# A change to a kernel

A Trainium2 kernel in raw Bass. Each change is traced through the code before it is run; then its result is given, and at the end why.

## The inputs

From the reference program:

~~~python
D_MODEL = 1024
BATCH = 1
SEQ = 512
DEPTH = 2
CHUNK = 64
Q_BLOCK = 128
HEAD_DIM = 64
N_HEADS_TOTAL = D_MODEL // HEAD_DIM
N_HEADS_B = N_HEADS_TOTAL // 4
N_HEADS_A = (N_HEADS_TOTAL - N_HEADS_B) // 2
N_HEADS_C = N_HEADS_TOTAL - N_HEADS_A - N_HEADS_B
DIFF_QK_DIM = HEAD_DIM // 2
DIFF_V_DIM = HEAD_DIM
WIDTH_A = N_HEADS_A * HEAD_DIM
WIDTH_B = N_HEADS_B * DIFF_V_DIM
WIDTH_C = N_HEADS_C * HEAD_DIM
B_QK_WIDTH = N_HEADS_B * 2 * DIFF_QK_DIM
D_MIX = WIDTH_A + WIDTH_B + WIDTH_C
IN_COLS = 3 * WIDTH_A + 2 * B_QK_WIDTH + WIDTH_B + 3 * WIDTH_C
LEFT_CHUNKS = 8
BAND = (LEFT_CHUNKS + 1) * CHUNK
REL_CLIP = 128
D_FF = 2816
NORM_EPS = 1e-6
NEG_INF = -1e30
FFN_RESIDUAL_WEIGHT = 0.5
N_META = 16
GROUP_HEAD_DIM = 64
D_MIX_2 = D_MODEL
ATTN_HEADS = 8
ATTN_HEAD_DIM = 64
D_ATTN = ATTN_HEADS * ATTN_HEAD_DIM
D_CONV = D_MIX_2 // 4
D_SC = D_MIX_2 - D_ATTN - D_CONV
CONV_KERNEL = 31
SC_KERNEL = 3
FFN_KERNEL = 3
RMS_EPS = 1e-6
LN_EPS = 1e-5
D_IN = sum(IN_SPLITS)
def setup_inputs(seed=0):
    out = dict(first_inputs(seed))
    for name, value in second_inputs(seed + 1).items():
        if name != "x":
            out[name + "_2"] = value
    return out
def setup_inputs(seed=0):
    import zlib
    import numpy as np
    out = dict(_drawn_inputs(seed))
    spreads = {}
    factors = {'diff_lambda_q1': 2.984,
     'diff_lambda_k1': 7.104,
     'a_dw_b_2': 4.28,
     'a_ln_g_2': 2.871,
     'a_ln_b_2': 8.0}
    for name, (base, spread) in spreads.items():
        noise = np.random.default_rng([zlib.crc32(name.encode()), seed]).standard_normal(out[name].shape)
        drawn = base * np.exp(spread * noise) if base else spread * noise
        out[name] = __import__('jax').numpy.asarray(drawn.astype(out[name].dtype))
    for name, factor in factors.items():
        out[name] = (out[name] * factor).astype(out[name].dtype)
    return out
~~~

## The kernel

This version passes the check below. Parts that the changes do not touch are left out, as marked.

~~~python
import math
from contextlib import ExitStack
import concourse.bass as bass
from concourse import mybir
F32 = mybir.dt.float32
F32R = mybir.dt.float32r
ALU = mybir.AluOpType
ACT = mybir.ActivationFunctionType
AX = mybir.AxisListType
P = 128
D = 1024
KD = D // P
FF = 2816
KF = FF // P
SEQ = 512
META = 16
LEAD = 4
LAYERS = 2
PAIR = 2 * P
QTM = (SEQ + META) // 2
# ... lines 21 to 25 left out
FFN_GRAN = UP_GRAN + DOWN_GRAN
# ... lines 27 to 57 left out
SPLIT2_DVE = 25
MIX2_GRAN = OUT2 + OUT_GRAN
TAPS = 31
QB = 5
# ... lines 62 to 66 left out
PAR_DWB, PAR_LNG, PAR_LNB, PAR_SUBLN, PAR_SCW = 176, 180, 184, 188, 190
# ... lines 68 to 76 left out
        self.tiles, self.tr = [], []
# ... lines 78 to 86 left out
        self.conv = conv
class Ffn:
    def __init__(self, gb, gb2, ev, hb, gate, up, upoff, down):
        self.gb, self.gb2, self.ev, self.hb = gb, gb2, ev, hb
# ... lines 91 to 95 left out
def schedule1():
    n = UNITS1
    steps = [Step() for s in range(n + LAG1 + 1)]
    for s, st in enumerate(steps):
        st.pv = []
# ... lines 101 to 107 left out
            st.pv = [s - LAG1 - 1]
            if st.pv[0] % 4 == 3:
                st.pairs = [st.pv[0] // 4]
# ... lines 111 to 122 stand in the diff
    return steps
def t_events1(steps):
    order = []
    for st in steps:
# ... lines 127 to 132 left out
    return {e: n for n, e in enumerate(order)}
# ... lines 134 to 150 left out
def schedule2():
    steps = [Step() for s in range(UNITS2 + 3)]
    items = [("h", g, hf, t) for g in range(8, PW2) for hf in range(2) for t in range(8)]
    for s, st in enumerate(steps):
        st.sc = s if s < UNITS2 else None
        st.tr = s - 2 if 2 <= s < UNITS2 + 2 else None
        st.pv = s - 3 if s >= 3 else None
        st.vt = s // QB if s % QB == 1 and s < UNITS2 else None
        st.sums = SUMS_STEP.get(s, (None, None, None))
        k = FILL2[s] if s < len(FILL2) else 0
        tiles, items = items[:k], items[k:]
        a, c = (k + 2) // 3, k - k // 3
        st.parts = [tiles[:a], tiles[a:c], tiles[c:]]
        st.pw = False
    assert not items
    steps[18].parts = [[("w", 0, 0), ("w", 0, 1)], [], [("w", 1, 0), ("w", 1, 1)]]
    steps[18].pw = True
    last = [("h", PW2 + 1, hf, t) for hf in range(2) for t in range(8)]
    steps[19].parts = [last[:6], last[6:11], last[11:]]
    steps[20].parts = [[], [("o", 0, 0)], [("o", 1, 0)]]
    steps[21].parts = [[], [("o", 0, 1), ("o", 1, 1)], [("o", 0, 6), ("o", 1, 6)]]
    steps[22].parts = [[("o", 0, 2), ("o", 1, 2)], [("o", 0, 4), ("o", 1, 4)], [("o", 0, 5), ("o", 1, 5)]]
    for st in steps:
        parts = [i for part in st.parts for i in part]
        st.halves = [(i[1], i[2]) for i in parts if i[0] == "h" and i[3] == 7]
        st.done = [g for g, hf in st.halves if hf == 1] + ([PW2] if ("w", 1, 1) in parts else [])
# ... lines 177 to 179 left out
    for st in steps:
# ... lines 181 to 188 left out
    return sum(k is not None for st in STEPS2[:step] for k in st.sums)
KIND = ["F1", "M1", "F1"] * LAYERS + ["M2", "F2"] * LAYERS
LAYER = [g // 3 for g in range(3 * LAYERS)] + [g // 2 for g in range(2 * LAYERS)]
# ... lines 192 to 194 left out
IN = [[(0, SEQ // 2), (SEQ // 2, SEQ // 2)] if k[1] == "1" else [(0, QTM), (QTM, QTM)] for k in KIND[:-1]]
# ... lines 196 to 207 left out
def pre(g, h):
    return 4 * g + h + 1
# ... lines 210 to 221 left out
def program(nc, I, out):
    with ExitStack() as ctx:
        def sb(name, shape, dt=F32):
# ... lines 225 to 227 left out
        TM = SEQ + META
        x = sb("x", [P, KD, TM])
        y = sb("y", [P, KD, TM])
        xhi, xlo = sb("xhi", [P, KD, TM], F32R), sb("xlo", [P, KD, TM], F32R)
        raw = [sb(f"raw{i}", [P, 1024]) for i in range(2)]
        whi = [sb(f"whi{i}", [P, 1024], F32R) for i in range(3)]
        wlo = [sb(f"wlo{i}", [P, 1024], F32R) for i in range(3)]
        SS = sb("S", [P, 6, TM + META])
        S = [SS[:, i, :] for i in range(6)]
# ... lines 237 to 239 left out
        ones = sb("ones", [P, SEQ])
        eps = sb("eps", [P, 1])
# ... lines 242 to 254 left out
        ps = ctx.enter_context(nc.psum_tensor("ps", [P, 8, 512], F32))
# ... lines 256 to 268 left out
        def ab(name, shape, dt=F32):
# ... lines 270 to 369 left out
            s.norm_sums = sem("norm_sums")
            s.norm_log = sem("norm_log")
# ... lines 372 to 378 left out
            s.y_summed = sem("y_summed")
# ... lines 380 to 431 left out
        CR = 2
        b1 = Stack(
            n=1, s=first_semaphores("b1",
                                    semaphores("b1")), T=SEQ, off=META, nh=1, TW=P, NT=4, GL=2 * FFN_GRAN + MIX1_GRAN,
            evf_layer=4 * UP_ITERS, conv=False)
        b2 = Stack(
            n=2, s=second_semaphores("b2", semaphores("b2")), T=TM, off=0, nh=2, TW=88, NT=6, GL=FFN_GRAN + MIX2_GRAN,
            evf_layer=2 * UP_ITERS, conv=True)
        last = Stack(
            n=2, s=b2.s, T=LEAD + SEQ, off=META - LEAD, nh=2, TW=b2.TW, NT=b2.NT, GL=b2.GL, evf_layer=b2.evf_layer,
            conv=True)
        def stack2(l):
            return last if l == LAYERS - 1 else b2
        def halves(b):
            return [(h * b.w, b.w) for h in range(b.nh)]
# ... lines 447 to 452 left out
        def load_raw(sp, b, g, slot, src, shape):
            sp.wait_ge(b.s.weights_split, g + 1)
            k, c = shape
            dst = raw[slot][:, 0:k * c].rearrange("p (k c) -> p k c", k=k)
            sp.dma_start(dst, src.rearrange("(k p) c -> p k c", p=P)).then_inc(b.s.weights_landed[slot], 16)
        def split_hi(act, b, g, g2, slot, n=1024, into=None):
            act.wait_ge(b.s.weights_landed[slot], 16 * g2 + 16)
            if into is None:
                act.wait_ge(b.s.granules_done, g + 1)
                into = whi[slot]
            act.activation(into[:, 0:n], raw[slot][:, 0:n], ACT.Copy).then_inc(b.s.weights_hi, 1)
        def split_lo(eng, b, g, slot, n=1024, handover=False, hi=None, lo=None):
            if handover:
                eng.wait_ge(b.s.weights_split, g + CR)
            eng.wait_ge(b.s.weights_hi, g + 1)
            hi, lo = (whi[slot], wlo[slot]) if hi is None else (hi, lo)
            eng.tensor_tensor(lo[:, 0:n], raw[slot][:, 0:n], hi[:, 0:n].bitcast(F32),
                              ALU.subtract).then_inc(b.s.weights_split, 1)
# ... lines 471 to 479 left out
        def home(g, m, q):
# ... lines 481 to 484 left out
            if m not in LATE[g] or (KIND[g][0] == "F" and q < 2):
                return whi[q % 2], wlo[q % 2]
            if KIND[g][0] == "F":
# ... lines 488 to 490 left out
            t = late1 if KIND[g] == "M1" else late2
            return t[:, 2 * j, :], t[:, 2 * j + 1, :]
        def obank(g, m, o):
            if KIND[g] == "M2":
                return 2 * (m % 2) + 4 * o
            return o if KIND[g] == "M1" and m == 0 else 4 * (m % 2) + 2 * o
        def sum_bank(g, what):
# ... lines 498 to 505 stand in the diff
        def xcols(g, h):
            t0, w = IN[g][h]
            return OFF[g] + t0, w
        def part_mm(pe, o, wh, wl, hi, lo, first, last):
            pe.matmul(o, wh, hi, start=first, stop=False)
            pe.matmul(o, wh, lo, start=False, stop=False)
            return pe.matmul(o, wl, hi, start=False, stop=last)
        def pe_post_sum(pe, g, h):
            t0, w = OUT[g][h]
            o = ps[:, sum_bank(g, "post 0") if h == 0 else sum_bank(g + 1, "post 1"), 0:w]
            if h == 0:
                pe.wait_ge(e.out_free, OUTS[g] + 3)
            pe.wait_ge(e.y_summed, ADDS[g + 1] - (2 if h == 0 and KIND[g][0] == "M" else 0))
            pe.matmul(o, ones[:, 0:P], acc[:, t0:t0 + w], start=True, stop=False)
            pe.wait_ge(e.y_squared, 8 * (g + 1) - (1 - h) * len(LATE[g]))
            pe.matmul(o, ones[:, 0:P], sq[0][:, t0:t0 + w], start=False, stop=False)
            pe.matmul(o, ones[:, 0:P], sq[1][:, t0:t0 + w], start=False, stop=True).then_inc(e.norm_sums, 1)
        def pe_pre_sum(pe, g, h):
            c0, w = xcols(g, h)
# ... lines 525 to 533 stand in the diff
            def tile(h, n, t):
                bank, wcol, c, start, stop = t
                t0, w = IN[g][h]
                ws = slice(wcol, wcol + P)
                return part_mm(pe, view(bank, h, not stop_any), whi[n][:, ws], wlo[n][:, ws], xhi[:, c, t0:t0 + w],
                               xlo[:, c, t0:t0 + w], start, stop)
            stop_any = any(t[4] for t in tiles[2])
            for h, (t0, w) in enumerate(IN[g]):
                pe.wait_ge(e.out_free, max(OUTS[g] - 1 + h, 0))
                for p in range(4):
                    now = [(n, t) for n in range(2) for t in tiles[n] if t[2] // 2 == p]
                    pe.wait_ge(e.x_hi, 8 * g + 4 * h + p + 1)
                    for n in range(2):
                        if h == 0 and any(n == i and t is tiles[n][0] for i, t in now):
                            pe.wait_ge(b.s.weights_split, gb + n + 1 + CR)
# ... lines 549 to 553 left out
                    for n, (bank, wcol, c, start, stop) in now:
                        ins = pe.matmul(view(bank, h), whi[n][:, wcol:wcol + P], xlo[:, c, t0:t0 + w],
                                        start=False, stop=stop)
                        if h == 1 and (bank, wcol, c, start, stop) == tiles[n][-1]:
                            ins.then_inc(b.s.granules_done, 1)
                    if h == 0 and p == 1 and g > 0:
                        pe_post_sum(pe, g - 1, 1)
                if h == 0:
                    pe.wait_ge(b.s.weights_split, gb + 2 + 1 + CR)
                    if g == 0:
                        pe.wait_ge(e.x_new, 7)
# ... lines 565 to 586 stand in the diff
            t0, w = OUT[g][h]
            act_norm(act, post(g, h), sum_bank(g, "post 0") if h == 0 else sum_bank(g + 1, "post 1"),
# ... lines 589 to 595 stand in the diff
            act.wait_ge(e.x_new, 8 * g + 4 * h + p + 1)
            for c in (2 * p, 2 * p + 1):
                ins = act.activation(xhi[:, c, t0:t0 + w], x[:, c, c0:c0 + w], ACT.Copy, scale=gain(col, LAYER[g], c))
            ins.then_inc(e.x_hi, 1)
        def act_x_square(act, g, h, p):
            c0, w = xcols(g, h)
            act.activation(y[:, 2 * p:2 * p + 2, c0:c0 + w], x[:, 2 * p:2 * p + 2, c0:c0 + w],
                           ACT.Square).then_inc(e.x_squared, 1)
        def dve_x_lo(dve, g, col, h, p):
            t0, w = IN[g][h]
            c0, _ = xcols(g, h)
# ... lines 607 to 613 left out
        def dve_x_sum(dve, g, h, ch):
            c0, w = xcols(g, h)
            dve.wait_ge(e.x_squared, 8 * g + 4 * h + 4)
            for n in (4, 2):
                a = y[:, 0:n, c0:c0 + w]
                ch(dve.tensor_tensor(a, a, y[:, n:2 * n, c0:c0 + w], ALU.add))
                ch.wait()
            dve.tensor_tensor(y[:, 0, c0:c0 + w], y[:, 0, c0:c0 + w], y[:, 1, c0:c0 + w],
                              ALU.add).then_inc(e.x_summed, 1)
        def pool_y(pool, b, g):
            def add(dst, src):
                pool.tensor_tensor(dst, dst, src, ALU.add).then_inc(e.y_summed, 1)
# ... lines 626 to 642 left out
        def act_yevac(act, b, g, m, post_col):
            for o in range(2):
# ... lines 645 to 647 left out
                dst = acc if c == 0 else sq[c % 2]
                act.activation(tview(b, dst[:, 0:b.T]), pview(b, obank(g, m, o)),
                               ACT.Square).then_inc(e.y_squared, 1)
            for o in range(2):
                c = 2 * m + o
                ins = act.activation(tview(b, y[:, c, OFF[g]:OFF[g] + b.T]), pview(b, obank(g, m, o)), ACT.Copy,
                                     scale=gain(post_col, LAYER[g], c))
            ins.then_inc(e.out_free, 1)
        def act_ypart(act, b, g, gb, nq, m, h, post_col):
# ... lines 657 to 660 left out
            else:
                act.wait_ge(b.s.granules_done, gb + nq * (m + 1) + CR)
# ... lines 663 to 670 left out
            for o in range(2):
                c = 2 * m + o
                ins = act.activation(y[:, c, y0:y0 + w], ps[:, b0 + o * step, 0:w], ACT.Copy,
                                     scale=gain(post_col, LAYER[g], c))
            ins.then_inc(e.out_free, 1)
        def dve_edge(dve, g, ch, factor, nxt, third=None):
            for h in range(2):
                t0, w = OUT[g][h]
                c0, _ = ycols(g, h)
# ... lines 680 to 688 left out
                for p in range(4):
                    x2 = x[:, 2 * p:2 * p + 2, c0:c0 + w]
# ... lines 691 to 695 left out
                        third()
                    if nxt is not None and p > 0:
                        dve_x_lo(dve, g + 1, nxt, h, p - 1)
# ... lines 699 to 706 stand in the diff
            for i, n_ in enumerate(P1):
                sp.dma_start(prow[0][16 * i:16 * i + 16, :], rows(n_)).then_inc(s_ld[0], 16)
            load_raw(sp, b, f.gb(0) + 1, 1, up_rows(0, 1), (4, PAIR))
# ... lines 710 to 712 left out
            for i, n_ in enumerate(["diff_lambda_q1", "diff_lambda_k1", "diff_lambda_q2", "diff_lambda_k2"]):
# ... lines 714 to 720 left out
        def sp_ffn(sp, b, l, f, first=False):
            def up_rows(i, q):
                W = f.gate if q < 2 else f.up
                return W[bass.ds(l * D + (q % 2) * 512, 512), bass.ds(i * PAIR + f.upoff * (q // 2), PAIR)]
# ... lines 725 to 729 left out
            if first:
                sp.wait_ge(s_revd, 16)
                b0 = rev_dram[0:1, P - 1:P]
                src = bass.AP(tensor=b0.tensor, offset=b0.offset, ap=[[640, 12], [-1, P], [1, SEQ]])
                sp.dma_start(tbias_dram, src).then_inc(s_tbias, 16)
            for m in range(DOWN_PAIRS):
# ... lines 736 to 742 stand in the diff
            if first:
# ... lines 744 to 749 stand in the diff
                    if apart:
                        for h, (t0, w) in enumerate(IN[0]):
                            ins = part_mm(pe, ps[:, bank + h, 0:w], whi[q % 2][:, wcol:wcol + P],
                                          wlo[q % 2][:, wcol:wcol + P], xhi[:, k, t0:t0 + w], xlo[:, k, t0:t0 + w],
                                          False, kk == 3)
                        continue
                    ins = tile_mm(pe, b, bank, q % 2, wcol,
                                  xhi[:, k, :], xlo[:, k, :], first and kk == 0, not first and kk == 3)
            ins.then_inc(b.s.granules_done, 1)
        def pe_out(pe, b, g, gb, qs, hi, lo, ready=None, second=None, begun=0):
            nq = len(qs)
            for m in range(begun, LATE[g][0]):
# ... lines 762 to 765 left out
                for q, kn in enumerate(qs):
                    pe.wait_ge(b.s.weights_split, gb + nq * m + q + 1 + CR)
# ... lines 768 to 774 left out
                    ins.then_inc(b.s.granules_done, 1)
            pe_late(pe, b, g, gb, [range(4 * q, 4 * q + kn) for q, kn in enumerate(qs)], hi, lo)
        def pe_late(pe, b, g, gb, qs, hi, lo):
            nq = len(qs)
            whole = 2 if KIND[g][0] == "F" else 0
            def tile(h, m, q, k, o):
                t0, w = OUT[g][h]
                wcol = (k % 4) * PAIR + o * P
                wh, wl = home(g, m, q)
                return part_mm(pe, ps[:, obank(g, m, o) + h, 0:w], wh[:, wcol:wcol + P], wl[:, wcol:wcol + P],
                               hi[:, k, t0:t0 + w], lo[:, k, t0:t0 + w], q == 0 and k == qs[0][0],
                               q == nq - 1 and k == qs[-1][-1])
            for q in range(whole):
# ... lines 788 to 790 left out
                pe.wait_ge(b.s.weights_split, gb + nq * m + q + 1 + CR)
# ... lines 792 to 795 left out
                ins.then_inc(b.s.granules_done, 1)
            for h in range(2):
                n = 0
                for m in LATE[g]:
                    if h == 0 and not whole:
                        pe.wait_ge(e.out_free, OUTS[g] + m - 1)
                    for q in range(whole, nq):
                        if h == 0:
                            pe.wait_ge(b.s.weights_split, gb + nq * m + q + 1 + CR)
# ... lines 805 to 810 left out
                        if h == 1:
                            ins.then_inc(b.s.granules_done, 1)
                    if h == 0:
                        ins.then_inc(e.part_done, 1)
        def pe_ffn(pe, b, g, f):
# ... lines 816 to 826 stand in the diff
            pe.wait_ge(b.s.hidden_free, f.ev(l) + 2 * UP_ITERS - 1 + CR)
            pe_out(pe, b, g, f.gb(l) + UP_GRAN, DOWN_Q, hhi, hlo,
                   lambda k: pe.wait_ge(b.s.hidden_lo, f.hb(l) + k + 1),
                   lambda: pe.wait_ge(b.s.hidden_free, f.ev(l) + 2 * UP_ITERS + CR))
        def act_ffn(act, b, g, f):
            l = LAYER[g]
# ... lines 833 to 835 left out
            def first_tap(i, up):
                for o in range(2):
                    act.wait_ge(b.s.up_in, 2 * f.hb(l) + 4 * i + 2 * up + o + 1)
                    act.activation(S[2 + 2 * up + o][:, 0:b.T], S[o][:, 2:2 + b.T], ACT.Copy,
                                   scale=tap(l, 2, 2 * i + o, up)).then_inc(b.s.last_tap, 1)
# ... lines 841 to 873 left out
        def out_hi(act, b, g, gb, gb2, qs, j):
# ... lines 875 to 881 left out
            if KIND[g][0] == "F":
                act.wait_ge(b.s.granules_done, gb + nq * late + {0: -1, 1: 0, 2: 1, 3: 1, 4: 2, 5: 2}[q] + CR)
            elif m == 1:
                act.wait_ge(b.s.granules_done, gb - (1 - q) + CR)
            elif m == late and q == 0:
                act.wait_ge(b.s.pv_done, (LAYER[g] + 1) * (UNITS1 if b.n == 1 else UNITS2))
            split_hi(act, b, gb + j, gb2 + j // 2, j % 2, n, into)
        def act_out(act, b, g, gb, gb2, qs, first=2):
# ... lines 890 to 894 left out
            def next_hi(j):
                if g + 1 < NSTAGES:
                    if j < 2:
                        act.wait_ge(b.s.granules_done, gb + nq * DOWN_PAIRS - 6 + j + 1 + CR)
                    first_hi(act, g + 1, j)
            for j in range(nq * late):
# ... lines 901 to 911 left out
                if j % nq == nq - 1:
                    act.wait_ge(b.s.granules_done, gb + j + 1 + CR)
# ... lines 914 to 947 left out
        def first_hi(act, g, j):
            b = b1 if KIND[g][1] == "1" else b2
            gb, gb2 = GB[KIND_AT[g]], GB2[KIND_AT[g]]
            split_hi(act, b, gb(LAYER[g]) + j, gb2(LAYER[g]) + j // 2, j % 2, into=whi[j])
# ... lines 952 to 962 stand in the diff
                                      ALU.mult).then_inc(b.s.up_in, 1)
                dve.wait_ge(b.s.up_in, 2 * f.hb(l) + 4 * i + 2 * up + 2)
                dve.sem_inc(b.s.hidden_free, 1)
# ... lines 966 to 979 left out
            def gate(i):
                dve.wait_ge(b.s.granules_done, gb + 4 * i + 2 + CR)
# ... lines 982 to 988 left out
            def up(i):
                dve.wait_ge(b.s.granules_done, gb + 4 * i + 4 + CR)
# ... lines 991 to 1004 left out
                lo_split(i + 1, 2)
# ... lines 1006 to 1009 left out
                for o in range(2):
                    dve.wait_ge(b.s.hidden_hi, f.hb(l) + 2 * i + o + 1)
                    h = bass.ds(2 * i + o, 1)
# ... lines 1013 to 1019 stand in the diff
                    ch(dve.memset(S[o][:, 0:2], 0.0))
            gate(0)
            lo_split(1, 0)
            lo_split(1, 1)
# ... lines 1024 to 1026 left out
            per = 6 if b.conv else 2
            with dve.Fori(1, UP_ITERS) as i:
                base, n0 = ch.base, ch.n
                ch.base = base + (i - 1) * per
                lo_split(i, 3)
# ... lines 1032 to 1038 left out
        def dve_out(dve, b, g, gb, qs, ch, first=2):
# ... lines 1040 to 1043 left out
            if KIND[g][1] == "1" and g + 1 < NSTAGES and KIND[g + 1][1] == "2":
                dve.wait_ge(b1.s.weights_split, LAYERS * b1.GL + CR)
                dve.sem_inc(b2.s.weights_split, CR)
# ... lines 1047 to 1054 left out
        def act_first(act):
# ... lines 1056 to 1064 left out
            act.sem_inc(b1.s.weights_landed[0], 16)
            act.activation(whi[2][:, :], raw2[:, :], ACT.Copy).then_inc(b1.s.weights_hi, 1)
# ... lines 1067 to 1083 left out
        mgb = lambda l: l * b1.GL + FFN_GRAN
# ... lines 1085 to 1087 left out
        def sp_mix1(sp, l):
            b = b1
            for p in range(8):
                for j in range(3):
                    g = 3 * p + j
                    src = win1[bass.ds(l * D, D), QKV1[p][j]:QKV1[p][j] + P]
                    load_raw(sp, b, mgb(l) + g, g % 2, src, (8, P))
                if p == 1:
                    sp.wait_ge(e.norm_sums, pre(3 * l + 1, 1))
# ... lines 1097 to 1102 left out
        def sp_wout(sp, b, l, gb, W):
            for m in range(DOWN_PAIRS):
                for q in range(2):
                    src = W[bass.ds(l * D + q * 512, 512), m * PAIR:(m + 1) * PAIR]
# ... lines 1107 to 1114 left out
        def pe_mix1(pe, l):
            b, s = b1, b1.s
            sub = l * 3 + 1
            U = l * UNITS1
            TE = l * len(TEV1)
            def gtile(g, t):
                if t == 0:
                    pe.wait_ge(s.weights_split, mgb(l) + g + 1 + CR)
# ... lines 1123 to 1125 left out
                if t == 7:
                    ins.then_inc(s.granules_done, 1)
            def otile(g, t):
                q = g - 24
                o, kk = (t // 4, t % 4) if q == 0 else (t % 2, t // 2)
                if t == 0:
                    pe.wait_ge(s.weights_split, mgb(l) + g + 1 + CR)
# ... lines 1133 to 1142 left out
                if t == 7:
                    ins.then_inc(s.granules_done, 1)
            def fill(tiles):
                for g, t in tiles:
                    (gtile if g < 24 else otile)(g, t)
# ... lines 1148 to 1194 left out
            def norm_sums(c):
# ... lines 1196 to 1200 left out
                pe_constants(pe)
            pe_first(pe, b, sub, mgb(l), [[(gbank1(g), t * P, t, t == 0, t == 7) for t in range(8)] for g in range(3)])
            for st in STEPS1:
# ... lines 1204 to 1211 stand in the diff
                    fill(st.parts[0])
                for u in st.pv:
                    pv(u)
                for u in st.tr:
                    ptrans(u, 1)
                if st.sc != 0:
                    fill(st.parts[1])
                if st.extra is not None:
                    norm_sums(0)
# ... lines 1221 to 1229 left out
        def act_mix1(act, l):
            b, s = b1, b1.s
            sub = l * 3 + 1
# ... lines 1233 to 1256 left out
            def exps(u):
# ... lines 1258 to 1267 left out
                for h in range(2):
                    act.wait_ge(s.max_done, l * MAX1 + 12 + 2 * (u - 12) + h + 1)
                    for m in range(2):
                        ins = act.activation(m1.w[u % 3][:, 2 * m + h, 0:n], ps[:, sbank(u, h, m), 0:n], ACT.Exp,
                                             bias=m1.nmax[u % 3][:, 2 * h + m:2 * h + m + 1],
# ... lines 1273 to 1276 left out
            def sigmoids(u):
# ... lines 1278 to 1283 left out
                act.activation(w[:, 2:4, 0:n], S_, ACT.Sigmoid, scale=-1.0).then_inc(s.exp_done, 1)
# ... lines 1285 to 1289 left out
            for n_step, st in enumerate(STEPS1):
# ... lines 1291 to 1313 left out
                if st.extra is not None:
                    for c in range(2):
                        act.wait_ge(s.transposed, TE + TEV1["x", c] + 1)
                        act.activation(m1.rb[:, c, :], ps[:, 2, :], ACT.Ln, bias=eps[:, :],
                                       scale=1.0 / 64).then_inc(s.transposed_out, 1)
                    act.wait_ge(s.transposed_out, TE + TEV1["x", 1] + 2)
                    act.activation(m1.rb[:, :, :], m1.rb[:, :, :], ACT.Exp, scale=-0.5).then_inc(s.b_act_steps, 1)
                if n_step == B_NORM + 2:
                    act.wait_ge(s.b_scaled, l + 1)
                    for c in range(2):
                        ins = act.activation(m1.ohi[:, 3 + c, :], m1.ob[:, c, :], ACT.Copy,
                                             scale=par[:, bass.ds(l + PAR_SUBLN, 1)])
                    ins.then_inc(s.b_hi, 1)
            act_out(act, b, sub, mgb(l) + 24, mgb2(l) + 12, OUT_Q)
        def dve_mix1(dve, l, ch):
            b, s = b1, b1.s
            sub = l * 3 + 1
            U = l * UNITS1
            TE = l * len(TEV1)
            def evac(g):
                p, j = divmod(g, 3)
                dve.wait_ge(s.granules_done, mgb(l) + g + 1 + CR)
                dst = (m1.q, m1.k, m1.vt)[j][p % 2]
# ... lines 1337 to 1339 left out
            dve.wait_ge(e.norm_made, pre(sub, 1))
# ... lines 1341 to 1416 left out
            for n_step, st in enumerate(STEPS1):
# ... lines 1418 to 1436 left out
                if n_step == B_NORM + 3:
                    dve.wait_ge(s.b_scaled, l + 1)
                    dve.wait_ge(s.b_hi, l + 1)
                    dve.scalar_tensor_tensor(out=m1.olo[:, 3:5, :], in0=m1.ob[:, :, :],
                                             scalar=par[:, bass.ds(l + PAR_SUBLN, 1)],
                                             in1=m1.ohi[:, 3:5, :].bitcast(F32), op0=ALU.mult,
# ... lines 1443 to 1450 stand in the diff
            ev=lambda l: l * b2.evf_layer, hb=lambda l: l * KF,
            gate=I["ffn_w_up_2"].rearrange("l d f -> (l d) f"), up=I["ffn_w_up_2"].rearrange("l d f -> (l d) f"),
            upoff=FF, down=I["ffn_w_down_2"].rearrange("l f d -> (l f) d"))
        g2b = lambda l: l * b2.GL
        g2b2 = lambda l: l * (b2.GL // 2)
# ... lines 1456 to 1459 left out
        def sp_mix2(sp, l):
            for g in range(OUT2):
# ... lines 1462 to 1464 left out
                c0 = COLS2[col2(g)]
                row = l * D if c0 else l * KD * P
                load_raw(sp, b2, g2b(l) + g, g % 2, win2[bass.ds(row, D), c0:c0 + P], (8, P))
            for m in range(DOWN_PAIRS):
                for j, q in enumerate(OUT2_ORDER):
                    src = wout2[bass.ds(l * D + q * 512, 512), m * PAIR:(m + 1) * PAIR]
                    load_raw(sp, b2, g2b(l) + OUT2 + 2 * m + j, j, src, (4, PAIR))
        def n_of(g):
            return 512 if g == PW2 else 1024
        def gbank(g):
            return {2: 4, 3: 6}.get(g, 2 if g < 8 and g % 2 == 0 else 0)
# ... lines 1476 to 1487 left out
        def pe_mix2(pe, l):
            b, s = b2, b2.s
            sub = 3 * LAYERS + 2 * l
# ... lines 1491 to 1493 left out
            def gtile(g, t):
                if t == 0:
                    pe.wait_ge(s.weights_split, g2b(l) + g + 1 + CR)
# ... lines 1497 to 1499 left out
                if t == 7:
                    ins.then_inc(s.granules_done, 1)
            def htile(g, hf, t):
                if t == 0:
                    if hf == 0:
                        pe.wait_ge(s.weights_split, g2b(l) + g + 1 + CR)
# ... lines 1506 to 1517 left out
                if t == 7:
                    ins.then_inc(s.half_done if hf == 0 else s.granules_done, 1)
            def wtile(o, k):
                if k == 0 and o == 0:
                    pe.wait_ge(s.weights_split, g2b(l) + PW2 + 1 + CR)
# ... lines 1523 to 1527 left out
                if k == 1:
                    ins.then_inc(s.granules_done if o else s.pw_done, 1)
# ... lines 1530 to 1534 left out
            def otile(o, k):
                if o == 0:
                    pe.wait_ge(s.weights_split, g2b(l) + OUT2 + OUT2_ORDER.index(k // 4) + 1 + CR)
# ... lines 1538 to 1543 left out
            def scores(u):
# ... lines 1545 to 1552 left out
                parts = [(0, min(n, SEQ), 0)] + ([(SEQ, n, 1)] if n > SEQ else [])
# ... lines 1554 to 1581 left out
            def ptrans(u, h, n_step):
# ... lines 1583 to 1586 left out
                if h == 0:
                    bank, c0 = tail_bank(qb)
# ... lines 1589 to 1595 left out
            def pv(u):
# ... lines 1597 to 1602 left out
                c0 = P * max(qb - 1, 0)
# ... lines 1604 to 1610 left out
            def sums(k, n_step):
# ... lines 1612 to 1625 left out
                for bank, (t0, w) in zip((SUMS_BANK, SUMS_BANK + 1), halves(b)):
                    for j, src in enumerate(srcs):
                        ins = pe.matmul(ps[:, bank, 0:w], mat[:, 0:P], src[:, t0:t0 + w],
                                        start=(j == 0), stop=(j == len(srcs) - 1))
                ins.then_inc(s.sums_done, 1)
            def fill(items):
# ... lines 1632 to 1646 stand in the diff
                    ptrans(st.tr, 0, n_step)
                if st.sc is not None:
                    scores(st.sc)
                fill(st.parts[0])
# ... lines 1651 to 1656 left out
                fill(st.parts[1])
# ... lines 1658 to 1667 left out
            ins.then_inc(s.granules_done, 1)
            pe.wait_ge(s.weights_split, g2b(l) + OUT2 + 2 + 1 + CR)
# ... lines 1670 to 1678 left out
            ins.then_inc(s.granules_done, 2)
            pe.wait_ge(s.weights_split, g2b(l) + OUT2 + 3 + 1 + CR)
# ... lines 1681 to 1683 left out
            ins.then_inc(s.granules_done, 1)
            pe_late(pe, b, sub, g2b(l) + OUT2, [range(4 * q, 4 * q + 4) for q in OUT2_ORDER], m2.ohi, m2.olo)
        def act_mix2(act, l):
            b, s = b2, b2.s
            sub = 3 * LAYERS + 2 * l
# ... lines 1689 to 1700 left out
            act.activation(m2.e, m2.e, ACT.Exp, scale=-1.0).then_inc(s.forget_steps, 1)
            act.wait_ge(s.forget_steps, l * 3 + 2)
            act.activation(m2.e, m2.e, ACT.Ln, bias=1.0).then_inc(s.forget_steps, 1)
# ... lines 1704 to 1714 left out
            def transposed(v, h):
# ... lines 1716 to 1719 left out
                if h == 0:
                    src = ps[0:2 * META, 6, 0:P] if qb == QB - 1 else ps[0:2 * META, 2, 3 * P:4 * P]
# ... lines 1722 to 1733 left out
            def exps(u):
# ... lines 1735 to 1739 left out
                for h in range(2):
                    ins = act.activation(m2.w[u % 3][:, h, 0:n], sv(u)[:, h, :], ACT.Exp,
                                         bias=m2.nmax[u % 3][:, h:h + 1], scale=1.0,
                                         accum_out=m2.sums[u % 3][:, h:h + 1])
                ins.then_inc(s.exp_done, 1)
            def outputs(v):
                p, qb, t0, nq, n = unit2(v)
                if qb in (0, QB - 1):
                    act.wait_ge(s.pv_done, U + v + 1)
                    dst, src = (y[:, p, 0:META], ps[:, 3, 0:META]) if qb == 0 else (y[:, p, META:TM], ps[:, 3, :])
                    act.activation(dst, src, ACT.Copy).then_inc(s.o_hi_out, 1)
# ... lines 1751 to 1768 left out
            def inverse(k):
                if k is None or k == "mean":
                    return
                dst = (m2.lrs if k == "variance" else head_tile(k))[:, 0:TM]
                act.wait_ge(s.sums_done, XE + SUMS2.index(k) + 1)
                act.activation(tview(b, dst), pview(b, SUMS_BANK), ACT.Ln,
                               bias=lneps[:, :] if k == "variance" else eps[:, :],
                               scale=1.0 / 256 if k == "variance" else 1.0 / 64).then_inc(s.sums_read, 1)
                act.wait_ge(s.sums_read, XE + SUMS2.index(k) + 2)
                act.activation(dst, dst, ACT.Exp, scale=-0.5).then_inc(s.norm_made, 1)
            def hi(c):
                act.wait_ge(s.head_scaled, l * 8 + HEADS_ORDER.index(c) + 1)
                act.activation(m2.ohi[:, c, :], y[:, c, :], ACT.Copy,
                               scale=gain(PAR_HEADG, l, c)).then_inc(s.head_hi, 1)
# ... lines 1783 to 1834 left out
        def dve_mix2(dve, l, ch):
# ... lines 1836 to 1857 left out
            def evac(g):
# ... lines 1859 to 1862 left out
                dst = tview(b, target(g))
# ... lines 1864 to 1870 left out
            def evac_half(g, hf):
# ... lines 1872 to 1878 left out
                dst = target(g)[:, t0:t0 + w]
# ... lines 1880 to 1903 left out
            def depthwise(n):
                for t, c in DW_OPS[dw_at[0]:dw_at[0] + n]:
                    w = par[:, bass.ds(l * 2 * TAPS + (PAR_DW + 2 * t + c), 1)]
                    src, dst = apad[:, c, t:t + TM], aconv[:, c, :]
# ... lines 1908 to 1922 left out
            dve.wait_ge(e.norm_made, pre(sub, 1))
# ... lines 1924 to 1965 left out
            for n_step, st in enumerate(STEPS2):
# ... lines 1967 to 2004 left out
                if n_step in OUT_STEP:
                    j = OUT_STEP[n_step]
                    hi_, lo_ = home(sub, 1, j % 2)
                    split_lo(dve, b, g2b(l) + OUT2 + j, j % 2, hi=hi_, lo=lo_)
                for c in LO_STEP.get(n_step, ()):
                    lo(c)
            assert dw_at[0] >= len(DW_OPS)
            lo(7)
            mul(3)
# ... lines 2014 to 2021 stand in the diff
        GB = {"f1": f1.gb, "m1": mgb, "f2": f2.gb, "m2": g2b, "f": fg.gb}
        GB2 = {"f1": f1.gb2, "m1": mgb2, "f2": f2.gb2, "m2": g2b2, "f": fg.gb2}
        def rows(name):
# ... lines 2025 to 2029 left out
        PSIZE = [96, 106, 124, 88, 88, 88]
        PCOL = [0, 96, 202, 326, 414, 502]
# ... lines 2032 to 2049 left out
        def pool_setup(pool):
# ... lines 2051 to 2053 left out
            pool.wait_ge(b1.s.weights_split, 2 + CR)
            pool.wait_ge(b1.s.weights_hi, 3)
            pool.tensor_tensor(wlo[2][:, :], raw2[:, :], whi[2][:, :].bitcast(F32),
                               ALU.subtract).then_inc(b1.s.weights_split, 1)
# ... lines 2058 to 2081 left out
        def dve_setup(dve, ch):
            dve.memset(ones[:, :], 1.0).then_inc(s_ones, 1)
            dve.memset(eps[:, :], EPS).then_inc(s_ones, 1)
            dve.memset(lneps[:, :], LN_EPS).then_inc(s_ones, 1)
            dve.sem_inc(b1.s.weights_split, CR)
# ... lines 2087 to 2090 left out
            dve.sem_inc(b1.s.o_lo_out, 1)
            dve.wait_ge(s_ones, 3)
            def copies(h, ps_):
                for p in ps_:
                    dve.wait_ge(s_xt, 4 * h + p + 1)
                    c0, w = xcols(0, h)
# ... lines 2097 to 2104 left out
            split_lo(dve, b1, 1, 1, handover=True)
# ... lines 2106 to 2110 left out
                dve_x_lo(dve, 0, col, 1, p)
            dve.wait_ge(s_xt, 2 * 4 + 1)
            ch(dve.tensor_copy(x[:, :, 0:META], ps[:, 1, 0:KD * META].rearrange("p (k t) -> p k t", k=KD)))
# ... lines 2114 to 2121 stand in the diff
                              ALU.mult).then_inc(s_rev, 1)
            dve.wait_ge(s_ld[4], 64)
            for i in range(2):
# ... lines 2125 to 2141 left out
        def act_setup(act):
# ... lines 2143 to 2146 left out
            act.sem_inc(b2.s.sums_read, 1)
            act.sem_inc(b2.s.half_out, 1)
# ... lines 2149 to 2161 left out
        def pe_setup(pe):
            pe.sem_inc(b1.s.granules_done, CR)
            pe.sem_inc(b2.s.granules_done, CR)
# ... lines 2165 to 2185 left out
            for i in range(1, 6):
                n_ = PSIZE[i]
                c0 = PCOL[i] - PSIZE[0]
                pe.transpose(ps[:, 3, c0:c0 + n_], prow[i][0:n_, :], ident[0:n_, 0:n_]).then_inc(s_pt, 1)
# ... lines 2190 to 2290 left out
~~~

## The check

Each version is built for the chip and then run in the instruction-level simulator with its race detector on. The run must end, and the outputs must be finite and agree with the reference within bounds. A version can fail by a data race, a semaphore race, a deadlock, NaN or inf, wrong values, a read of memory that it has not written, or a refusal by the build. The simulator fills memory that was never written with NaN and refuses most reads of bytes that still belong to an earlier tile.

## Change 1, to the kernel above

~~~diff
--- before.py
+++ after.py
@@ -111,12 +111,13 @@
     for p in range(7):
         tiles = [(3 * p + 3 + j, t) for j in range(3) for t in range(8)]
         for i in range(4):
-            steps[4 * p + i].tiles = tiles[6 * i:6 * i + 6]
+            n = ([0, 8, 14, 19, 24] if p == 0 else [0, 6, 12, 18, 24])[i:i + 2]
+            steps[4 * p + i].tiles = tiles[n[0]:n[1]]
     tiles = OUT_TILES
     for i, k in enumerate(OUT_FILL):
         steps[28 + i].tiles, tiles = tiles[:k], tiles[k:]
     for st in steps:
-        st.parts = [st.tiles[0:2], st.tiles[2:4], st.tiles[4:6]]
+        st.parts = [st.tiles[0:2], st.tiles[2:4], st.tiles[4:]]
         st.done_in = [[g for g, t in part if t == 7] for part in st.parts]
         st.done = [g for part in st.done_in for g in part]
     steps[B_NORM].extra = "norm"
@@ -498,8 +499,11 @@
             if what == "post 0":
                 return 0
             n = {"post 1": 0, "pre 0": 1, "pre 1": 2}[what]
-            return {"F1": (1, 3, 1), "M1": (6, 4, 6), "M2": (6, 6, 7), "F2": (6, 6, 7), None: (4, 4, 4)}[
+            return {"F1": (1, 3, 1), "M1": (6, 4, 6), "M2": (1,), "F2": (1,), None: (4,)}[
                 KIND[g] if g < NSTAGES else None][n]
+        def spare(g, h):
+            w = IN[g][h][1]
+            return ps[:, 2 * h:2 * h + 2, w:w + w // 2]
         def ycols(g, h):
             t0, w = OUT[g][h]
             return OFF[g] + t0, w
@@ -525,9 +529,15 @@
             pe.wait_ge(e.x_summed, 2 * g + h + 1)
             if g > 0:
                 pe.wait_ge(e.norm_log, post(g - 1, 1))
-            pe.matmul(ps[:, sum_bank(g, f"pre {h}"), 0:w], ones[:, 0:P], y[:, 0, c0:c0 + w],
-                      start=True, stop=True).then_inc(e.norm_sums, 1)
-        def pe_first(pe, b, g, gb, tiles, rest=()):
+            if KIND[g][1] == "1":
+                pe.matmul(ps[:, sum_bank(g, f"pre {h}"), 0:w], ones[:, 0:P], y[:, 0, c0:c0 + w],
+                          start=True, stop=True).then_inc(e.norm_sums, 1)
+                return
+            for i in range(2):
+                ins = pe.matmul(spare(g, h)[:, i, :], ones[:, 0:P], y[:, 0, c0 + i * (w // 2):c0 + (i + 1) * (w // 2)],
+                                start=True, stop=True)
+            ins.then_inc(e.norm_sums, 1)
+        def pe_first(pe, b, g, gb, tiles):
             def view(bank, h, apart=False):
                 t0, w = IN[g][h]
                 return ps[:, bank, t0:t0 + w] if b.nh == 1 and not apart else ps[:, bank + h, 0:w]
@@ -565,22 +575,15 @@
                 half = len(tiles[2]) // 2
                 for t in tiles[2][:half]:
                     tile(h, 2, t)
-                if h == 1:
-                    pe_pre_sum(pe, g, 0)
                 for t in tiles[2][half:]:
                     ins = tile(h, 2, t)
-                if h == 1:
-                    pe_pre_sum(pe, g, 1)
-            for h in range(2):
-                if rest:
-                    pe.wait_ge(e.norm_log, pre(g, h))
-                for t in rest:
-                    ins = tile(h, 2, t)
             ins.then_inc(b.s.granules_done, 1)
+            pe_pre_sum(pe, g, 0)
         def act_norm(act, idx, bank, dst):
-            w = dst.shape[1]
             act.wait_ge(e.norm_sums, idx)
-            act.activation(dst, ps[:, bank, 0:w], ACT.Ln, bias=eps[:, :], scale=1.0 / D).then_inc(e.norm_log, 1)
+            src, log = (ps[:, bank, 0:dst.shape[1]], dst) if isinstance(bank, int) else (
+                bank, dst.rearrange("p (a t) -> p a t", a=2))
+            act.activation(log, src, ACT.Ln, bias=eps[:, :], scale=1.0 / D).then_inc(e.norm_log, 1)
             act.wait_ge(e.norm_log, idx)
             act.activation(dst, dst, ACT.Exp, scale=-0.5).then_inc(e.norm_made, 1)
         def act_post_norm(act, g, h):
@@ -589,7 +592,7 @@
                      bc[:, t0:t0 + w])
         def act_pre_norm(act, g, h):
             t0, w = IN[g][h]
-            act_norm(act, pre(g, h), sum_bank(g, f"pre {h}"), r[:, t0:t0 + w])
+            act_norm(act, pre(g, h), sum_bank(g, f"pre {h}") if KIND[g][1] == "1" else spare(g, h), r[:, t0:t0 + w])
         def act_x_hi(act, g, col, h, p):
             t0, w = IN[g][h]
             c0, _ = xcols(g, h)
@@ -699,8 +702,9 @@
                 if nxt is not None:
                     dve_x_lo(dve, g + 1, nxt, h, 3)
             if nxt is not None:
-                for h in range(2):
-                    dve_x_sum(dve, g + 1, h, ch)
+                dve_x_sum(dve, g + 1, 0, ch)
+                fourth_lo(dve, g + 1)
+                dve_x_sum(dve, g + 1, 1, ch)
         def sp_first(sp, b, f, up_rows):
             sp.dma_start(xin[:, 0:2, :], tokens[:, 0:2, :]).then_inc(s_ld[1], 16)
             load_raw(sp, b, f.gb(0), 0, up_rows(0, 0), (4, PAIR))
@@ -736,7 +740,7 @@
                 for q, k in enumerate(DOWN_Q):
                     src = f.down[bass.ds(l * FF + q * 512, k * P), m * PAIR:(m + 1) * PAIR]
                     load_raw(sp, b, f.gb(l) + UP_GRAN + 6 * m + q, q % 2, src, (k, PAIR))
-        def pe_up_granule(pe, b, l, f, i, q):
+        def pe_up_granule(pe, b, l, f, i, q, between=None):
             g = f.gb(l) + 4 * i + q
             pe.wait_ge(b.s.weights_split, g + 1 + CR)
             first = q % 2 == 0
@@ -744,6 +748,8 @@
                 pe.wait_ge(b.s.hidden_free, f.ev(l) + 2 * i + q // 2 + 1)
             apart = isinstance(i, int) and not b.conv
             for o in range(2):
+                if o == 1 and between is not None:
+                    between()
                 for kk in range(4):
                     k = 4 * (q % 2) + kk
                     bank, wcol = 4 * (q // 2) + 2 * o, kk * PAIR + o * P
@@ -816,11 +822,8 @@
             l = LAYER[g]
             tiles = [[(4 * (q // 2) + 2 * o, kk * PAIR + o * P, 4 * (q % 2) + kk, q % 2 + kk == 0, q == 1 and kk == 3)
                       for kk in range(4) for o in range(2)] for q in range(3)]
-            rest = []
-            if b.conv:
-                tiles[2], rest = tiles[2][0::2], tiles[2][1::2]
-            pe_first(pe, b, g, f.gb(l), tiles, rest)
-            pe_up_granule(pe, b, l, f, 0, 3)
+            pe_first(pe, b, g, f.gb(l), tiles)
+            pe_up_granule(pe, b, l, f, 0, 3, lambda: pe_pre_sum(pe, g, 1))
             with pe.Fori(1, UP_ITERS) as i:
                 for q in range(4):
                     pe_up_granule(pe, b, l, f, i, q)
@@ -952,11 +955,14 @@
         def first_lo(dve, g, j):
             b = b1 if KIND[g][1] == "1" else b2
             split_lo(dve, b, GB[KIND_AT[g]](LAYER[g]) + j, j % 2, hi=whi[j], lo=wlo[j])
+        def fourth_lo(dve, g):
+            b = b1 if KIND[g][1] == "1" else b2
+            split_lo(dve, b, GB[KIND_AT[g]](LAYER[g]) + 3, 1, handover=(g == 0))
         def dve_ffn(dve, b, g, f, ch):
             l = LAYER[g]
             gb = f.gb(l)
             def lo_split(i, q):
-                split_lo(dve, b, gb + 4 * i + q, q % 2, handover=(g == 0 and isinstance(i, int) and q == 3))
+                split_lo(dve, b, gb + 4 * i + q, q % 2)
             def conv(i, up):
                 for o in range(2):
                     dve.tensor_tensor(tview(b, S[o][:, 2:2 + b.T]), pview(b, 4 * up + 2 * o), tview(b, r[:, 0:b.T]),
@@ -1013,7 +1019,6 @@
                     dve.tensor_tensor(hlo[:, h, 0:b.T].rearrange("p a t -> p (a t)"), S[4 + o][:, 0:b.T],
                                       hhi[:, h, 0:b.T].rearrange("p a t -> p (a t)").bitcast(F32),
                                       ALU.subtract).then_inc(b.s.hidden_lo, 1)
-            lo_split(0, 3)
             dve.wait_ge(e.norm_made, pre(g, 1))
             if b.conv:
                 for o in range(2):
@@ -1204,8 +1209,9 @@
                 for u in st.tr:
                     ptrans(u, 0)
                 if st.sc == 0:
-                    for part in st.parts:
-                        fill(part)
+                    fill(st.tiles[:4])
+                    pe_pre_sum(pe, sub, 1)
+                    fill(st.tiles[4:])
                 if st.sc is not None:
                     scores(st.sc)
                 if st.sc != 0:
@@ -1443,8 +1449,8 @@
                                              op1=ALU.subtract).then_inc(s.b_lo, 1)
             dve_out(dve, b, sub, mgb(l) + 24, OUT_Q, ch)
         def pool_mix1(pool, l):
-            for g in range(3, 26):
-                split_lo(pool, b1, mgb(l) + g, g % 2, handover=(g == 3))
+            for g in range(4, 26):
+                split_lo(pool, b1, mgb(l) + g, g % 2, handover=(g == 4))
         fg = Ffn(
             gb=lambda l: l * b2.GL + MIX2_GRAN,
             gb2=lambda l: l * (b2.GL // 2) + MIX2_GRAN // 2,
@@ -1632,15 +1638,10 @@
                 for kind, *a in items:
                     {"h": htile, "w": wtile, "o": otile}[kind](*a)
             pe_first(pe, b, sub, g2b(l), [[(gbank(g), t * P, t, t == 0, t == 7) for t in range(8)] for g in range(3)])
-            pe.wait_ge(s.weights_split, g2b(l) + 3 + 1 + CR)
-            for h, (t0, w) in enumerate(halves(b)):
-                pe.wait_ge(e.norm_log, pre(sub, h))
+            for g in range(3, 8):
                 for t in range(8):
-                    ins = part_mm(pe, ps[:, gbank(3) + h, 0:w], whi[1][:, t * P:t * P + P], wlo[1][:, t * P:t * P + P],
-                                  xhi[:, t, t0:t0 + w], xlo[:, t, t0:t0 + w], t == 0, t == 7)
-            ins.then_inc(s.granules_done, 1)
-            for g in range(4, 8):
-                for t in range(8):
+                    if g == 3 and t == 4:
+                        pe_pre_sum(pe, sub, 1)
                     gtile(g, t)
             for n_step, st in enumerate(STEPS2):
                 if st.tr is not None:
@@ -2014,8 +2015,8 @@
             lo(3)
             dve_out(dve, b, sub, g2b(l) + OUT2, OUT_Q, ch, 4)
         def pool_mix2(pool, l):
-            for g in range(3, SPLIT2_DVE):
-                split_lo(pool, b2, g2b(l) + g, g % 2, n_of(g), handover=(g == 3))
+            for g in range(4, SPLIT2_DVE):
+                split_lo(pool, b2, g2b(l) + g, g % 2, n_of(g), handover=(g == 4))
         KIND_AT = ["f1", "m1", "f2"] * LAYERS + ["m2", "f"] * LAYERS
         PRE = {"f1": PAR_FF1PRE, "m1": PAR_MIXPRE, "f2": PAR_FF2PRE, "m2": PAR_MIXPRE2, "f": PAR_FFPRE2}
         POST = {"f1": PAR_FF1POST, "m1": PAR_MIXPOST, "f2": PAR_FF2POST, "m2": PAR_MIXPOST2, "f": PAR_FFPOST2}
@@ -2114,8 +2115,9 @@
             dve.wait_ge(s_pt, 6)
             dve.tensor_copy(par[:, PSIZE[0]:PCOL[5] + PSIZE[5]],
                             ps[:, 3, 0:PCOL[5] + PSIZE[5] - PSIZE[0]]).then_inc(s_pc, 1)
-            for h in range(2):
-                dve_x_sum(dve, 0, h, ch)
+            dve_x_sum(dve, 0, 0, ch)
+            fourth_lo(dve, 0)
+            dve_x_sum(dve, 0, 1, ch)
             dve.wait_ge(s_ld[3], 16)
             dve.tensor_copy(rev[:, 640 - 257:640], relin[:, ::-1]).then_inc(s_rev, 1)
             dve.tensor_scalar(rev[:, 0:640 - 257], ones[0:12, 0:640 - 257], relin[:, 256:257], None,
~~~

### Trace

1. Hunks in diff order.
 - `schedule1`: step 0 takes tiles 0:8, then 8:14, 14:19, 19:24 for p=0. Part 3 becomes `[4:]`.
 - `sum_bank`: "post 1" entering M2/F2 moves from bank 6 to bank 1; their pre banks vanish. `spare` is banks 2h, 2h+1, columns w to 1.5w.
 - `pe_pre_sum`: two half-width matmuls into `spare` for kinds ending in 2.
 - `pe_first`: `rest` and its `norm_log` waits go; pre sum 0 moves to the end and pre sum 1 leaves.
 - `act_norm`/`act_pre_norm`: accept a two-bank source.
 - `dve_edge`, `dve_setup`: `fourth_lo` between the two x sums.
 - `pe_up_granule`, `pe_ffn`: pre sum 1 inside granule 3.
 - `dve_ffn`: `lo_split(0, 3)` removed, and its handover with it.
 - `pe_mix1`, `pe_mix2`: pre sum 1 after four tiles of granule 3; M2 granule 3 now uses `gtile`.
 - Pool splits start at 4 instead of 3.

2. Tile counts. For p=0 the slices are 8+6+5+5 = 24; for other p, 6 each. Step 0 is exactly granule 3, so its t==7 lies in part 3 and `done` lists granule 3. In step 0 PE runs `st.tiles[:4]`, pre sum 1, `st.tiles[4:]`: all eight tiles once. Step 1 has parts of 2, 2, 2; step 2 has 2, 2, 1. No tile is lost.

3. `spare` shape. w = QTM = 264, so columns 264:396, inside 512. Each matmul has 132 columns of y, halves at c0 and c0+132; the two views are [P, 2, 132]. ACT writes `dst.rearrange("p (a t) -> p a t", a=2)`, also [P, 2, 132] from 264 columns. Half i lands in r at 132i, matching y. The single `norm_sums` increment is on the second matmul, and the skill's TensorE page says matmuls complete in program order, so it covers both.

4. Does `start=True` in `spare` spoil the results beside it? The Trainium skill's PSUM page says the first matmul clears bits for the whole 2 KiB bank, not data. F2 banks 0 to 3 hold q=0 and q=1, whose groups have stopped when `pe_first` ends. M2 has gbank(0)=2 and gbank(1)=0, likewise complete; gbank(2)=4 and gbank(3)=6 are elsewhere. The open granule-3 groups at pre sum 1 are F2 banks 4,5 (o=0) and M2 banks 6,7. `spare(g, 1)` is 2,3. No open group shares a cleared bank.

5. Bank collisions on 0 to 3? ACT reads 0,1 for pre 0 while PE writes 2,3 or 4 to 7: different banks. DVE evacuates gate results only after `dve.wait_ge(e.norm_made, pre(g, 1))` in F2 and the matching wait in M2, hence after ACT has read both spares. PE rewrites F2 gate banks only after the `hidden_free` wait. M2's granule 4 goes to bank 2; its release wait stands in left-out lines of `gtile`, which served granule 4 before too.

6. Post 1 in bank 1. `pe_post_sum(pe, g - 1, 1)` runs at h==0, p==1, while the h=0 tiles of granules 0 and 1 write only banks 0 and 2. The h=1 tiles write bank 1 after `x_hi` reaches 8g+4+p+1. Is ACT's Ln finished with bank 1 by then? `act_x_hi` waits for `x_new` of half 1, which is the normalized half; the lines of `dve_edge` that read `bc` are left out, but the half-1 data can come only from that norm, and ACT issues it before its half-1 x_hi. Was bank 1 free of the previous stage? At h=0 the wait is OUTS[g]-1, leaving only the last out of m=3, half 1: banks 5,7 after F, or 3,7 after M2. Bank 1 is not among them. For the closing stage, `None: (4,)` with index 0 keeps bank 4.

7. Removed waits. `rest` waited for `norm_log` because bank 6 held a pre sum when F2's o=1 tiles reached banks 6,7; M2 granule 3 had the same wait. Those sums now sit in banks 0 to 3, so the waits have nothing left to guard. For F1 the up tiles use 4 to 7 and sums use 3 and 1; bank 1 also held post 1, and `pe.wait_ge(e.norm_log, post(g - 1, 1))` still precedes.

8. `fourth_lo` and the weight ring. With CR = 2, `split_hi` of granule 3 waits `granules_done` >= gb+4, meaning granules 0 and 1 done; both increment inside the h=1 pass of `pe_first`, before any pre sum. DVE waits `weights_hi` >= gb+4, then overwrites wlo[1], whose reader granule 1 is done through that chain. The raw slot is 3%2 = 1 in all kinds and n = 1024. Does `pe_first` need anything DVE issues after `fourth_lo`? It needs x_hi, which ACT makes, and x_lo, which DVE finishes in the loop before; pre sum 0 needs `x_summed` 2g+1, issued before it. No cycle in these lines.

9. `weights_split` order. At g=0, `handover` waits 3+2 = 5: granules 0, 1 and Pool's 2 are split. DVE increments granule 3, then Pool's `handover=(g == 4)` waits mgb+6, four splits plus CR. In F stages DVE goes on to granule 4 itself. Increments stay ordered between the engines.

10. Is there a cycle through ACT? Pre norm 1 now needs `x_summed` 2g+2, behind `fourth_lo`, behind ACT's `split_hi` of granule 3. If ACT issued pre norm 1 ahead of that split it would hang. The ACT order is in left-out lines; the printed lines cannot settle it, and nothing printed shows the bad order.

11. Granule 3 before pre sum 1. If `gtile(3, 0)` waited on an evacuation, DVE would be waiting on pre norm 1. In M2 bank 6 is used by no earlier granule of the stage, so no evacuation is needed, though the wait's form is unseen. In M1 `gbank1` and lines 1123 to 1125 are left out, so this stays undecided there. Scores of unit 0 need evacuated q and k, hence norm pre 1, so neither they nor the scores after them can reach bank 6 while ACT still reads M1's sum.

12. SP in M1 waits `norm_sums` pre 1 at p==1 after loading granules 3 to 5. Load 5 needs split 3, from DVE; PE needs only granule 3 before pre sum 1. This completes. In the setup `fourth_lo` precedes the rev copies, while the SP wait on `s_revd` follows the up loads, so granule 3's load does not depend on it in the printed lines.

13. Weighing. Every printed semaphore count, bank and shape agrees. The remaining risk is a hang through the unseen ACT order or a `gtile` wait. The riskiest new access is the post 1 sum in bank 1, closed by `pe.wait_ge(e.x_hi, 8 * g + 4 * h + p + 1)`. The forecast is a pass, with deadlock as the likeliest alternative.

Verdict before the run: it passes the check (chance of passing: 71 in 100).

### Result

The version passed the check. It also gave the right result on a Trainium2 chip.

## Why change 1 passed

A near version failed with a data race:

~~~text
PsumBankConflict: PSUM bank conflict (core 0): PE WRITE(ps) and the earlier Activation READ(ps) both use PSUM bank 3, partitions 0-31, and nothing orders them: the earlier instruction is Activation instruction #1489 and engine PE is only synchronized with Activation instructions through #1482.
Prior Instruction I-4015 : ACT Activation out=[dt.float32@y_set+3432:[[4224, 128], [1, 264]]] in=[dt.float32@ps_set+1536:[[4096, 128], [1, 264]], 0, dt.float32@par_set+118:[[590, 128], [1, 1]], 0] func=ActivationFunctionType.Copy 
[cut]
~~~

From that version to this one:

~~~diff
--- before.py
+++ after.py
@@ -500,5 +500,5 @@
                 return 0
             n = {"post 1": 0, "pre 0": 1, "pre 1": 2}[what]
-            return {"F1": (1, 3, 1), "M1": (6, 4, 6), "M2": (3,), "F2": (3,), None: (4,)}[
+            return {"F1": (1, 3, 1), "M1": (6, 4, 6), "M2": (1,), "F2": (1,), None: (4,)}[
                 KIND[g] if g < NSTAGES else None][n]
         def spare(g, h):
~~~

The fragile place is the bank of the sum that `pe_post_sum(pe, g - 1, 1)` writes during the next stage's h=0 pass. By then PE has waited on `e.out_free` only up to `max(OUTS[g] - 1 + h, 0)` with h=0, so the previous stage's last evacuation, m=3 half 1, may still be reading PSUM.

`obank` gives that evacuation banks 5 and 7 after F. After M2 it gives `2 * (m % 2) + 4 * o`, plus 1 for the half: banks 3 and 7. The line `"M2": (1,), "F2": (1,)` puts the sum in bank 1, which is in neither pair.

The near version differs only in having `(3,)` there. Its message shows the ACT read at ps offset 1536 = 3*512, bank 3, writing y offset 3432 = 6*528 + 264: c=6, half 1, so m=3, o=0 of M2. The other party is likely the first post-sum matmul, since the PE instruction is cut. That matmul stands after the wait on `e.y_summed` and before the one on `e.y_squared`. Both count work on the squares; in the printed `act_yevac` the squares come before the `ACT.Copy` reads (in `act_ypart`, which evacuates by halves, those lines are left out), and only `out_free` follows the copies.

The message states the missing order; the Trainium skill's PSUM page gives the rule that two engines may not use one bank and quadrant at once.

The trace in hindsight. Step 6 decided it: "banks 5,7 after F, or 3,7 after M2. Bank 1 is not among them". The near run confirms bank 3 after M2, and the pass agrees that bank 1 is free.

Step 4 is false in "open granule-3 groups at pre sum 1 are F2 banks 4,5 (o=0)": those have just stopped at kk == 3, and the open ones are o=1, banks 6,7. Its conclusion stands, as `spare(g, 1)` is banks 2,3.

Step 13 is incomplete in naming only `pe.wait_ge(e.x_hi, 8 * g + 4 * h + p + 1)` as the closing line: that guards the later overwrite of bank 1; the earlier reader is closed by the `out_free` wait together with `obank`.

Step 3 takes w = 264 for every stage of the second stack, but the printed `IN` list covers `KIND[:-1]` only; the closing F2's width is in left-out lines, and the shapes agree for any even w. Steps 10 and 11 rested on left-out lines, step 5 partly; the pass settles the feared hang and the unseen bank release in the simulator.

To carry over. When a sum moves to another PSUM bank and its stage starts before the previous stage's last evacuation is waited for, list the banks that this evacuation still reads for every preceding stage kind, and check which semaphore covers those reads.
